# A change to a kernel

A Trainium2 kernel in raw Bass. Each change is traced through the code before it is run; then its result is given, and at the end why.

## The inputs

From the reference program:

~~~python
D_MODEL = 1024
BATCH = 1
SEQ = 256
DEPTH = 2
N_CONV_LAYERS = DEPTH // 2
N_MLA_LAYERS = DEPTH - N_CONV_LAYERS
CONV_WIDTH = 3
V_HEAD_DIM = 128
N_HEADS = D_MODEL // V_HEAD_DIM
QK_NOPE_DIM = 128
QK_ROPE_DIM = 64
KV_LORA_RANK = D_MODEL // 4
Q_LORA_RANK = 3 * D_MODEL // 8
D_FF = -(-8 * D_MODEL // (3 * 256)) * 256
ROPE_THETA = 10000.0
RMS_EPS = 1e-6
Q_BLOCK = 128
DEPTH_2 = 1
EPS = 1e-6
GRID_W = 64
D_MIX = D_MODEL
GLA_HEADS = 4
GLA_DK = 64
GLA_DV = 128
GLA_KEY_WIDTH = GLA_HEADS * GLA_DK
GLA_WIDTH = GLA_HEADS * GLA_DV
GLA_GATE_RANK = 16
GLA_GATE_NORM = 16.0
GLA_CHUNK = 64
ATT_HEADS = 8
ATT_KV_HEADS = 2
ATT_HEAD_DIM = 64
ATT_WIDTH = ATT_HEADS * ATT_HEAD_DIM
ATT_KV_WIDTH = ATT_KV_HEADS * ATT_HEAD_DIM
N_GROUPS = 8
EXPERTS_PER_GROUP = 8
N_EXPERTS = N_GROUPS * EXPERTS_PER_GROUP
TOP_K = 2
D_EXPERT = 512
MOE_BLOCK = 128
D_IN = 2336
_drawn_inputs = setup_inputs
def setup_inputs(seed=0):
    out = dict(first_inputs(seed))
    for name, value in second_inputs(seed + 1).items():
        if name != "x":
            out[name + "_2"] = value
    return out
def setup_inputs(seed=0):
    import zlib
    import numpy as np
    out = dict(_drawn_inputs(seed))
    spreads = {}
    factors = {'conv_ffn_norm_g': 3.571,
     'kv_norm_g': 6.471,
     'kv_latent_norm_g': 5.748,
     'mla_norm_g': 8.0,
     'mla_q_norm_g': 8.0,
     'mla_ffn_norm_g': 3.34,
     'gla_up_fwd_bias_2': 3.766,
     'gla_up_bwd_bias_2': 4.036,
     'gla_out_gain_2': 4.461,
     'q_norm_gain_2': 3.543,
     'k_norm_gain_2': 4.444,
     'att_out_gain_2': 4.831,
     'norm2_gain_2': 2.947,
     'b_group_2': 8.0,
     'b_expert_2': 7.219,
     'final_gain_2': 2.826}
    for name, (base, spread) in spreads.items():
        noise = np.random.default_rng([zlib.crc32(name.encode()), seed]).standard_normal(out[name].shape)
        drawn = base * np.exp(spread * noise) if base else spread * noise
        out[name] = __import__('jax').numpy.asarray(drawn.astype(out[name].dtype))
    for name, factor in factors.items():
        out[name] = (out[name] * factor).astype(out[name].dtype)
    return out
~~~

## The kernel

This version passes the check below. Parts that the changes do not touch are left out, as marked.

~~~python
import concourse.bass as bass
from concourse import mybir
import numpy as np
F32 = mybir.dt.float32
F32R = mybir.dt.float32r
I32 = mybir.dt.int32
U32 = mybir.dt.uint32
ALU = mybir.AluOpType
ACT = mybir.ActivationFunctionType
AX = mybir.AxisListType.X
P = 128
T = 256
TT = T // P
D = 1024
KD = D // P
# ... lines 16 to 19 left out
HEADS = 8
NOPE = 128
ROPE = 64
# ... lines 23 to 27 left out
AH, AKV, AD = 8, 2, 64
NG, EPG = 8, 8
NE = NG * EPG
DE = 512
CAP = 32
QUAD = P // CAP
BIG_NEG = -3.0e38
UNIT = 2048
# ... lines 36 to 41 stand in the diff
U_CONV = 0
N_CONV = 4 * JC
# ... lines 44 to 50 left out
U_WOUT = U_WIN + N_WIN
# ... lines 52 to 55 left out
for _name, _n in (("conv_norm", 8), ("conv_w", 24), ("ffn1_norm", 8), ("kv_norm", 8), ("mla_norm", 8),
                  ("ffn2_norm", 8), ("norm1", 8), ("kv_latent", 2), ("q_norm", 3), ("att_out", 4),
                  ("up_f_bias", 2), ("up_b_bias", 2), ("gla_out", 1), ("final_norm", 8), ("norm2", 8)):
    ROWS[_name] = _at
    _at += _n
NROWS = _at
# ... lines 62 to 68 stand in the diff
NCONST = _at
N_EYE = CONST["iota"][0]
def shape_constants():
    c = np.zeros((P, NCONST), np.float32)
    def put(name, a):
        at, n = CONST[name]
        c[:, at:at + n] = a
    p = np.arange(P)
    put("ident", np.eye(P))
    put("iota", np.arange(64)[None, :] + 0 * p[:, None])
    put("before", p[:, None] < p[None, :])
    put("ones", 1.0)
    tri = np.where(p[None, :] <= p[:, None], 0.0, BIG_NEG)
    put("causal", np.concatenate([tri, np.zeros((P, P)), tri], axis=1))
# ... lines 83 to 89 stand in the diff
        row, col = (t // 64).astype(np.float32), (t % 64).astype(np.float32)
        ang = np.concatenate([row[:, None] * inv, col[:, None] * inv], axis=1).astype(np.float32)
        at = CONST["ax_cos"][0] + 32 * tt
        c[:, at:at + 32] = np.cos(ang)
        at = CONST["ax_sin"][0] + 32 * tt
        c[:, at:at + 32] = np.sin(ang)
    freq = np.float32(10000.0) ** (-np.arange(0, 64, 2, dtype=np.float32) / np.float32(64))
    put("freq", freq[None, :] + 0 * p[:, None])
    put("half", -0.5)
    return c
def program(nc, a, consts_d, out):
    sems, chained = {}, {}
    def s(name):
        name = chained.get(name, name)
        if name not in sems:
            sems[name] = nc.alloc_semaphore(name)
        return sems[name]
    stages = {}
    for kind, runs in (
# ... lines 109 to 117 left out
            ("hi", [("cvx", 4), ("ffn1x", 4), ("mlaq", 4), ("mlax", 4), ("cq", 2), ("cl", 1), ("ffn2x", 4), ("n1x", 4), ("og", 2),
                    ("mo", 2)]),
            ("lo", [("cvx", 4), ("ffn1x", 4), ("mlaq", 4), ("mlax", 4), ("cq", 2), ("cl", 1), ("ffn2x", 4), ("n1x", 4), ("og", 2),
                    ("mo", 2)]),
            ("h", [("cv", 3), ("ffn1", 3), ("mla", 3), ("ffn2", 3), ("mix", 3)])):
        base = 0
# ... lines 124 to 130 left out
        base = 0
# ... lines 132 to 135 left out
        sem, base = stages.get(name, (name, 0))
        return s(sem), base + n
    def sb(name, shape, dt=F32):
        return nc.alloc_sbuf_tensor(name, shape, dt)
    kept_slot = sb("kept_slot", [P, 2, UNIT])
    assert nc.lookup_mloc(kept_slot).addr == KEPT_AT
    ring = sb("ring", [P, RAW + 2 * SPLIT, UNIT])
    raw = ring[:, 0:RAW, :]
    w_split = nc.alloc_sbuf_tensor_at("w_split", [P, SPLIT, 2, UNIT], F32R, offset=RING_AT + RAW * UNIT * 4)
    assert nc.lookup_mloc(ring).addr == RING_AT
# ... lines 146 to 167 stand in the diff
          for q, name in enumerate(("oT_hi", "oT_lo"))]
    def const(name):
        at, n = CONST[name]
        return cst[:, at:at + n]
    ident = const("ident")
    def col(name, i=0):
        return pcol[:, ROWS[name] + i:ROWS[name] + i + 1]
    def wk(at, n):
        assert at + n <= WORK
        return work[:, at:at + n]
    def bank(b, n=512, at=0):
        return ps[:, b, at:at + n]
    def num(u, i=None):
        return u if i is None else i * RAW + u
    def load(sp, u, unit, i=None):
        src, n = unit
# ... lines 184 to 186 left out
    def load_pair(sp, q, unit):
# ... lines 188 to 191 left out
        sp.dma_start(ring[:, pair_at(q) + 1, :], unit[0]).then_inc(s(f"raw_full{(U_WOUT + q) % RAW}"), 16)
    def pair_hi(act, q):
        u = U_WOUT + q
        act.wait_ge(s(f"raw_full{u % RAW}"), 16 * (u // RAW + 1))
        act.activation(w_pair[:, pair_at(q), :], ring[:, pair_at(q) + 1, :], ACT.Copy).then_inc(s("hi_done"), 1)
    def pair_lo(dve, q):
        dve.wait_ge(s("hi_done"), U_WOUT + q + 1)
        dve.tensor_tensor(w_pair[:, pair_at(q) + 1, :], ring[:, pair_at(q) + 1, :], w_pair[:, pair_at(q), :].bitcast(F32), ALU.subtract)\
            .then_inc(s("raw_read"), 1)
    def split_hi(act, u, n, i=None):
# ... lines 202 to 205 left out
        act.activation(w_split[:, u % SPLIT, 0, 0:n], raw[:, u % RAW, 0:n], ACT.Copy).then_inc(s("hi_done"), 1)
    def split_lo(dve, u, n, i=None):
        dve.wait_ge(s("hi_done"), num(u + 1, i))
        dve.tensor_tensor(w_split[:, u % SPLIT, 1, 0:n], raw[:, u % RAW, 0:n],
                          w_split[:, u % SPLIT, 0, 0:n].bitcast(F32), ALU.subtract).then_inc(s("raw_read"), 1)
    def lo_half(dve, u, half):
        n = size[u] // 2
        at = slice(n * half, n * half + n)
        dve.wait_ge(s("hi_done"), u + 1)
        return dve.tensor_tensor(w_split[:, u % SPLIT, 1, at], raw[:, u % RAW, at], w_split[:, u % SPLIT, 0, at].bitcast(F32), ALU.subtract)
    def first_hi(act):
        half = UNIT // 2
        act.wait_ge(s("first_half"), 16)
        act.activation(w_split[:, 0, 0, 0:half], raw[:, 0, 0:half], ACT.Copy).then_inc(s("first_hi"), 1)
        act.wait_ge(s("raw_full0"), 16)
        act.activation(w_split[:, 0, 0, half:UNIT], raw[:, 0, half:UNIT], ACT.Copy).then_inc(s("hi_done"), 1)
# ... lines 222 to 231 left out
    def weights(u, k, c):
# ... lines 233 to 235 left out
        return (w_split[:, v, 0, 0:k * c].rearrange("p (k c) -> p k c", k=k),
                w_split[:, v, 1, 0:k * c].rearrange("p (k c) -> p k c", k=k))
    def passes(pe, out_ap, stat_hi, stat_lo, mov_hi, mov_lo, first, last):
        pe.matmul(out_ap, stat_hi, mov_hi, start=first, stop=False, skip_group_check=True)
        pe.matmul(out_ap, stat_hi, mov_lo, start=False, stop=False, skip_group_check=True)
        return pe.matmul(out_ap, stat_lo, mov_hi, start=False, stop=last, skip_group_check=True)
# ... lines 242 to 244 left out
    def by_channel(pe, u, out_bank, x, i=None, ready=None, halves=False):
        if halves:
            pe.wait_ge(s("first_lo"), 1)
        else:
            unit_ready(pe, u, i)
        hi, lo = weights(u, KD, 256)
        for f in range(2):
            for k in range(KD):
                if halves and f == 0 and k == KD // 2:
                    unit_ready(pe, u, i)
                if ready is not None and f == 0 and k % 2 == 0:
                    pe.wait_ge(*mark(ready, k // 2 + 1))
                last = passes(pe, bank(out_bank, T, f * T), hi[:, k, f * P:(f + 1) * P], lo[:, k, f * P:(f + 1) * P],
                              x[0][:, k, :], x[1][:, k, :], k == 0, k == KD - 1)
        last.then_inc(s("used"), 1)
    def by_token(pe, u, outs, x, chunks, k, c, n, first, last_unit, cols=None, i=None, between=None, ready=None, tiles=range(TT)):
        unit_ready(pe, u, i)
        hi, lo = weights(u, k, c)
        for tt in tiles:
            for part in range(len(outs[tt])):
                for q, ch in enumerate(chunks):
                    if ready is not None and tt == 0 and part == 0 and q % 2 == 0:
                        pe.wait_ge(*mark(ready, ch // 2 + 1))
                    cs = slice(part * n, part * n + n) if cols is None else cols
                    last = passes(pe, outs[tt][part], x[0][:, ch, tt * P:(tt + 1) * P], x[1][:, ch, tt * P:(tt + 1) * P],
                                  hi[:, q, cs], lo[:, q, cs], first and q == 0, last_unit and q == len(chunks) - 1)
                if between is not None and (tt, part) in ((0, 1), (1, 0)):
                    last.then_inc(s("all_acc"), 1)
                    if tt:
                        between()
        return last
    xT = (xT_hi, xT_lo)
    xS = (xS_hi, xS_lo)
    ACC = [[bank(4), bank(5)], [bank(6), bank(7)]]
    def clear_acc(pe, prev=None):
        if prev is not None:
            pe.wait_ge(*mark(f"{prev}_h", 3))
        for tt in range(TT):
            for part in range(2):
                pe.matmul(ACC[tt][part][:, 0:P], zeros[:, :], zeros[:, :], start=True, stop=False, skip_group_check=True)
# ... lines 285 to 297 left out
    for j in range(JC):
        for q in range(4):
            size[4 * j + q] = UNIT
    for u in range(U_FFN1, U_MLA):
        size[u] = UNIT
    for q, (_, n) in enumerate(mla_units):
        size[U_MLA + q] = n
    for u in range(U_FFN2, U_WIN):
        size[u] = UNIT
    for q, (_, n) in enumerate(win_units):
        size[U_WIN + q] = n
    for q in range(4):
        size[U_WOUT + q] = UNIT
# ... lines 311 to 314 left out
    zeros = sb("zeros", [P, P], F32R)
    sel = sb("sel", [P, TT, P])
# ... lines 317 to 334 left out
        for tt in range(TT):
# ... lines 336 to 341 left out
        for tt in range(TT):
# ... lines 343 to 350 left out
        for tt in range(TT):
# ... lines 352 to 354 left out
        for tt in range(TT):
# ... lines 356 to 391 left out
    def both_rstd_pool(pool, tag, at=4):
# ... lines 393 to 397 left out
        for tt in range(TT):
# ... lines 399 to 402 left out
        for tt in range(TT):
            last = pe.matmul(bank(b, P, P * tt), const("ones"), sel[:, tt, :], start=True, stop=True, skip_group_check=True)
        last.then_inc(s("rstd_T"), 1)
    def rstd_rows_out(dve, tag, b):
        dve.wait_ge(s("rstd_T"), rb_turns[tag])
        dve.tensor_copy(rb[:, :], bank(b, T)).then_inc(s("rb"), 1)
    def rb2(n):
        return rb[:, None, :].broadcast_to([P, n, T])
    def operand_act(act, tag, psum_tag, banks, gain, dst, first=0, at=0, also=None):
        for b, (pb, n) in enumerate(banks):
            act.wait_ge(*mark(psum_tag, at + b + 1))
            if also is not None:
                act.wait_ge(*mark(also, b + 1))
            for q in range(n):
                k = first + 2 * b + q
                last = act.activation(dst[0][:, k, :], bank(pb, T, q * T), ACT.Copy, scale=gain(2 * b + q))
            last.then_inc(s("all_hi"), 1)
    def operand_dve(dve, tag, banks, gain, dst, first=0):
        for b, (pb, n) in enumerate(banks):
            dve.wait_ge(*mark(f"{tag}_hi", b + 1))
            for q in range(n):
                k = first + 2 * b + q
                last = dve.scalar_tensor_tensor(dst[1][:, k, :], bank(pb, T, q * T), gain(2 * b + q),
                                                dst[0][:, k, :].bitcast(F32), ALU.mult, ALU.subtract)
            last.then_inc(s("all_lo"), 1)
    NORM_BANKS = [(0, 2), (1, 2), (2, 2), (3, 2)]
# ... lines 429 to 437 left out
    def parameter_columns(pe, part, b):
# ... lines 439 to 443 left out
        pe.transpose(bank(b, n), work[0:n, ROW_AT + P * part:ROW_AT + P * part + P], ident[0:n, 0:n]).then_inc(s("pcol_T"), 1)
# ... lines 445 to 478 left out
        last = by_token(pe, u, ACC, (aT_hi[:, j % 2], aT_lo[:, j % 2]), [0, 1], 2, D, 512, False, j == JC - 1,
                        between=first_rows(pe, "cv", "ffn1") if j == JC - 1 else None)
        last.then_inc(s("used"), 1)
    def conv_act(act):
# ... lines 483 to 488 left out
        for j in range(JC):
# ... lines 490 to 499 left out
            act.activation(wk(CV, 512), bank(conv_bank(j, 0)), ACT.Copy).then_inc(s("cv_c"), 1)
# ... lines 501 to 513 left out
    def conv_dve(dve):
# ... lines 515 to 523 left out
        for j in range(JC):
# ... lines 525 to 554 left out
            if j == ROWS_AT:
# ... lines 556 to 559 left out
                dve.tensor_tensor(gain, gain, pcol[:, ROWS["final_norm"]:ROWS["final_norm"] + KD], ALU.mult).then_inc(s("norm1_gain"), 1)
# ... lines 561 to 570 left out
    def ffn_pe(pe, n, base):
        t = f"ffn{n}"
        prev, after = (("cv", "mla"), ("mla", "n1"))[n - 1]
        other_rows(pe, prev, t)
        def up(u, parity, i=None, ready=None):
# ... lines 576 to 580 left out
            if ready is not None:
                pe.wait_ge(s("rb"), rb_turns[t])
# ... lines 583 to 587 left out
        up(base, 0, ready=f"{t}x_lo")
# ... lines 589 to 602 left out
        def a_hi(slot_j, jj, used, i=None):
# ... lines 604 to 620 left out
    def ffn_dve(dve, n, base, gain, prev):
# ... lines 622 to 628 left out
        dve.wait_ge(s("rb"), rb_turns[t])
# ... lines 630 to 688 left out
        for tt in range(TT):
# ... lines 690 to 705 left out
    def halves_rope(dve, x, dst, tt, groups):
# ... lines 707 to 714 left out
        dve.tensor_tensor(dst[:, :, 0:32], t[0], t[1], ALU.subtract)
        dve_step(dve, dve.tensor_tensor(dst[:, :, 32:64], t[2], t[3], ALU.add))
    def mla_pe(pe):
        u = U_MLA
        other_rows(pe, "ffn1", "mla")
        for q in range(2):
            by_token(pe, u + q, [[bank(4, QR)], [bank(5, QR)]], xS, range(4 * q, 4 * q + 4), 4, QR, QR,
                     q == 0, q == 1, ready="mlaq_lo").then_inc(s("used"), 1)
        def latents(q):
            by_token(pe, u + 2 + q, [[bank(6, 320)], [bank(7, 320)]], xT, range(4 * q, 4 * q + 4), 4, 320, 320,
                     q == 0, q == 1, ready="mlax_lo").then_inc(s("used"), 1)
        latents(0)
        pe.wait_ge(s("latents"), 1)
        for c in range(3):
            for tt in range(TT):
                last = pe.transpose(bank(2 + c // 2, P, (c % 2) * T + tt * P), wk(CQ + QR * tt + c * P, P), ident)
            if c:
                last.then_inc(s("lat_T"), 1)
        latents(1)
        def plain_queries(unit, b, heads):
            unit_ready(pe, unit)
            hi, lo = weights(unit, 3, NOPE * heads)
# ... lines 737 to 743 stand in the diff
            hi, lo = weights(unit, 3, ROPE * HEADS)
# ... lines 745 to 751 stand in the diff
            hi, lo = weights(unit, 2, 1024)
            for hh in range(4):
                for k in range(2):
                    cs = slice(256 * hh, 256 * hh + NOPE)
                    last = passes(pe, bank(b + hh // 2, T, (hh % 2) * T), hi[:, k, cs], lo[:, k, cs], xT_hi[:, 6 + k, :], xT_lo[:, 6 + k, :],
                                  k == 0, k == 1)
            last.then_inc(s("keys"), 1)
        def values(unit, units):
            hi, lo = weights(unit, 2, 1024)
            for tt in range(TT):
                for k in range(2):
                    ts = slice(tt * P, tt * P + P)
                    m = [w[:, k, :].rearrange("p (h c) -> p h c", c=256)[:, :, NOPE:256] for w in (hi, lo)]
                    last = passes(pe, bank(6 + tt).rearrange("p (h c) -> p h c", c=VD), xT_hi[:, 6 + k, ts], xT_lo[:, 6 + k, ts],
# ... lines 766 to 773 left out
        def scores(t):
# ... lines 775 to 777 left out
            for tt in range(TT):
# ... lines 779 to 781 left out
                pe.matmul(o, work[:, QN + qs.start:QN + qs.stop], wk(KN + T * t, n), start=True, stop=False, skip_group_check=True)
                last = pe.matmul(o, work[r, QPT + T * (t // 2) + P * tt:QPT + T * (t // 2) + P * tt + P],
                                 work[r, KPT:KPT + n], start=False, stop=True, skip_group_check=True)
            last.then_inc(s("scores"), 1)
        def head(t):
# ... lines 787 to 796 left out
            if t >= 2:
# ... lines 798 to 803 left out
                pe.matmul(bank(3, T, o), wk(VV + VD * v, VD), pt[:, 0:T], start=True, stop=False, skip_group_check=True)
                pe.matmul(bank(3, P, o + P), wk(VV + 1024 + VD * v, VD), pt[:, T:384], start=False, stop=True, skip_group_check=True)\
# ... lines 806 to 812 stand in the diff
        pe.wait_ge(*mark("cq_lo", 2))
        plain_queries(u + 4, 0, 4).then_inc(s("used"), 1)
# ... lines 815 to 819 left out
        last.then_inc(s("lat_T"), 1)
        for tt in range(TT):
            last = pe.transpose(bank(3, P, tt * P), wk(KPE + P * tt, P), ident)
        last.then_inc(s("lat_T"), 1)
# ... lines 824 to 853 left out
    def mla_act(act):
        u = U_MLA
        squares_act(act, "ffn1", "mla", 0)
        operand_act(act, "mlaq", "mla_T", NORM_BANKS, lambda k: col("mla_norm", k), xS)
        squares_act(act, "ffn1", "mla", 1)
        ahead_hi(act, u - 1)
        operand_act(act, "mlax", "mla_T", NORM_BANKS, lambda k: col("kv_norm", k), xT, also="mlaq_lo")
# ... lines 861 to 864 left out
                last = act.activation(wk(2048 + 512 * tt, n), bank(b + tt, n), ACT.Square, scale=small[:, 4 + tt:5 + tt], accum_out=small[:, at + tt:at + tt + 1])
            last.then_inc(s("all_ssq"), 1)
# ... lines 867 to 873 stand in the diff
        act.wait_ge(*mark("latkv_ssq", 1))
        ahead_hi(act, u + 3)
        def queries_read(done, first, heads, b):
            act.wait_ge(*done)
            act.activation(wk(QN + T * first, T * heads), ps[:, b:b + heads // 2, :].rearrange("p b n -> p (b n)"), ACT.Copy).then_inc(s("qn_read"), 1)
        def keys_read(q, b):
            act.wait_ge(s("keys"), q + 1)
            act.activation(wk(KN + 1024 * q, 1024), ps[:, b:b + 2, :].rearrange("p b n -> p (b n)"), ACT.Copy).then_inc(s("kn_read"), 1)
        def rotated_read(half):
            act.wait_ge(s("qpe_T"), half + 1)
            act.activation(wk(QPT + 512 * half, 512), bank(half), ACT.Copy).then_inc(s("qpt"), 1)
        def head(t):
            if t < HEADS:
# ... lines 887 to 890 left out
                for tt, (c0, n) in enumerate(((0, P), (P, T))):
# ... lines 892 to 894 left out
            if 1 <= t <= HEADS:
# ... lines 896 to 898 left out
                    act.wait_ge(s("att"), v - 1)
                act.activation(wk(PT + 384 * (v % 2), 384), bank(2, 384), ACT.Copy).then_inc(s("pt_read"), 1)
# ... lines 901 to 907 stand in the diff
        act.wait_ge(s("lat_T"), 4)
        act.activation(wk(KPT, T), bank(3, T), ACT.Copy).then_inc(s("kpt"), 1)
# ... lines 910 to 931 left out
    def mla_dve(dve):
        u = U_MLA
        add_sums(dve, u, "ffn1", u + 1)
        operand_dve(dve, "mlaq", NORM_BANKS, lambda k: col("mla_norm", k), xS)
        ahead_lo(dve, u - 1)
        operand_dve(dve, "mlax", NORM_BANKS, lambda k: col("kv_norm", k), xT)
# ... lines 938 to 941 left out
        for tt in range(TT):
            last = dve.tensor_scalar(wk(CQ + QR * tt, QR), bank(4 + tt, QR), small[:, 14 + tt:15 + tt], small[:, 4 + tt:5 + tt],
# ... lines 944 to 950 stand in the diff
        for tt in range(TT):
            dve.tensor_scalar(wk(CL + 256 * tt, 256), bank(6 + tt, KVR), small[:, 18 + tt:19 + tt], small[:, 4 + tt:5 + tt],
# ... lines 953 to 956 left out
        for tt in range(TT):
# ... lines 958 to 966 left out
        def values_read(unit, q):
            dve.wait_ge(s("used"), unit + 1)
# ... lines 969 to 981 left out
        def head(t):
# ... lines 983 to 989 left out
                dve.tensor_scalar(pb[:, 0:P], pb[:, 0:P], small[:, m + 6:m + 7], None, ALU.mult)
                dve.tensor_scalar(pb[:, P:384], pb[:, P:384], small[:, m + 7:m + 8], None, ALU.mult).then_inc(s("probs"), 1)
# ... lines 992 to 998 stand in the diff
        operand_dve(dve, "cl", [(2, 2)], lambda k: col("kv_latent", k), xT, first=6)
        dve.wait_ge(s("used"), u + 6)
# ... lines 1001 to 1019 left out
        ahead_lo(dve, u + 11)
    GROW = 9216
# ... lines 1022 to 1028 stand in the diff
        for tt in range(TT):
            dve.tensor_tensor(h[:, tt, :], h[:, tt, :], wk(GROW, D), ALU.mult).then_inc(s("gained"), 1)
        dve.wait_ge(*mark("end1_rstd", 1))
# ... lines 1032 to 1035 left out
        for tt in range(TT):
            dve.tensor_scalar(h[:, tt, :], h[:, tt, :], small[:, 4 + tt:5 + tt], None, ALU.mult).then_inc(s("normed_h"), 1)
        dve.wait_ge(*mark("n1_rstd", 1))
        dve_step(dve, dve.tensor_tensor(small[:, SCALES:SCALES + 2], small[:, 24:26], small[:, 4:6], ALU.mult))
        rstd_rows_dve(dve, "n1", SCALES)
# ... lines 1041 to 1047 stand in the diff
            act.activation(wk(D * tt, D), h[:, tt, :], ACT.Square, accum_out=small[:, 6 + tt:7 + tt]).then_inc(s("all_ssq"), 1)
    def end1_pool(pool):
# ... lines 1050 to 1052 left out
    GQ, GK, GV, SG, ZT, QK, AV = 2048, 2560, 3072, 4096, 5120, 5632, 6912
# ... lines 1054 to 1062 left out
    REF = (CH // 2 - 1, CH // 2)
    LAST = (CH - 1, 0)
# ... lines 1065 to 1075 stand in the diff
        unit_ready(pe, u + 3)
        hi, lo = weights(u + 3, KD, 160)
# ... lines 1078 to 1093 stand in the diff
        halves(8, 4, 0)
        pe.wait_ge(s("qk"), 1)
# ... lines 1096 to 1101 left out
        for tt in range(TT):
# ... lines 1103 to 1106 left out
    def gla_scores_pe(pe):
        pe.wait_ge(*mark("qe_ke", 1))
        pe.wait_ge(*mark("sg_read", 1))
        for d in range(2):
            for n in range(NCH):
                for r in range(2):
                    for par in range(2):
# ... lines 1114 to 1117 left out
                        last = pe.matmul(ps[half, 6 + par, c:c + CH], work[rows, A[1] + at:A[1] + at + CH],
                                         work[rows, A[0] + at:A[0] + at + CH], start=True, stop=True, skip_group_check=True)
# ... lines 1120 to 1146 left out
        for tt in range(TT):
# ... lines 1148 to 1167 left out
        for tt in range(TT):
# ... lines 1169 to 1175 left out
    def win_act(act):
# ... lines 1177 to 1180 left out
        act.wait_ge(s("rb"), rb_turns["n1"])
        for tt in range(TT):
# ... lines 1183 to 1202 left out
        for tt in range(TT):
# ... lines 1204 to 1209 left out
        act.activation(wk(KT, T), bank(2, T), ACT.Copy).then_inc(s("akt"), 1)
# ... lines 1211 to 1217 left out
        for tt in range(TT):
# ... lines 1219 to 1222 left out
    def qk_squares_dve(dve):
        parts = [(A[5], 0, 1024), (A[6], 1024, 256)]
        dve.wait_ge(*mark("qk_read", 1))
        for at, first, n in parts:
# ... lines 1227 to 1229 left out
        for at, first, n in parts:
# ... lines 1231 to 1233 left out
        dve.tensor_scalar(small[:, 170:190], small[:, 88:108], 1.0 / AD, EPS, ALU.mult, ALU.add).then_inc(s("all_mean"), 1)
# ... lines 1235 to 1237 left out
    def rope_tabs_pool(pool):
        pool.wait_ge(s("rowp"), 16 * 4)
# ... lines 1240 to 1256 left out
        for tt in range(TT):
# ... lines 1258 to 1262 left out
        for tt in range(TT):
# ... lines 1264 to 1266 left out
    def qk_scaled_pool(pool):
        pool.wait_ge(*mark("qkn_rstd", 1))
        groups = wk(QK, 1280).rearrange("p (g c) -> p g c", c=AD)
        pool.tensor_tensor(groups, groups, small[:, 190:210][:, :, None].broadcast_to([P, 20, AD]), ALU.mult).then_inc(s("qk"), 1)
    def win_dve(dve):
# ... lines 1272 to 1278 left out
        dve.wait_ge(s("rb"), rb_turns["n1"])
        dve.wait_ge(s("used"), u + 4)
        dve.tensor_tensor(work[0:16, ZT:ZT + 512].rearrange("p (z t) -> p z t", z=2), ps[0:16, 6, :].rearrange("p (z t) -> p z t", z=2),
                          rb[0:16, None, :].broadcast_to([16, 2, T]), ALU.mult).then_inc(s("zt"), 1)
# ... lines 1283 to 1333 left out
    def gla_masked_dve(dve):
        dve.wait_ge(s("mask_room"), 1)
        dve.wait_ge(*mark("gscores", 1))
        for d in range(2):
            for half in range(2):
                rows = slice(64 * half, 64 * half + 64)
                at = CONST["keep_b" if d else "keep_f"][0]
                mask = cst[rows, at:at + 64].bitcast(U32)[:, None, :].broadcast_to([64, 4, 64])
                for par in range(2):
                    dst = work[rows, A[(3, 7)[d]]:A[(3, 7)[d]] + 1024].rearrange("p (g c) -> p g c", c=2 * P)[:, :, par * P + 64 * half:par * P + 64 * half + 64]
# ... lines 1344 to 1346 left out
    def gla_states_dve(dve):
# ... lines 1348 to 1351 left out
        for q in range(3):
            for d in range(2):
                n = q + 1 if d == 0 else 2 - q
                m = n - 1 if d == 0 else n + 1
                for r in range(2):
# ... lines 1357 to 1359 left out
                    else:
                        prev = wk(A[(5, 8)[d]] + 256 * (m - 1 if d == 0 else m) + DV * r, DV)
                        at = A[2] + 512 * d + T * r + CH * m + LAST[d]
                        last = dve.scalar_tensor_tensor(dst, prev, work[:, at:at + 1], added(d, m, r), ALU.mult, ALU.add)
# ... lines 1364 to 1366 left out
    def gla_sum_dve(dve):
        dve.wait_ge(*mark("past_read", 1))
        dve.wait_ge(*mark("own", 1))
        for tt in range(TT):
            for par in range(2):
                o = lambda v: v.rearrange("p (r q c) -> p r q c", q=2, c=DV)[:, :, par, :]
# ... lines 1373 to 1381 stand in the diff
    def gqa_pe(pe):
        def scores(t):
            c, par = slot(t)
            rows = slice(64 * par, 64 * par + 64)
            for tt in range(TT):
                last = pe.matmul(bank(t % 2, T, T * tt), xw(QT, 1024)[rows, T * c + P * tt:T * c + P * tt + P],
                                 work[rows, KT:KT + T], start=True, stop=True, skip_group_check=True)
            last.then_inc(s("ascores"), 1)
        def turned(v):
            if v:
                pe.wait_ge(s("apt_read"), v)
            for kk in range(TT):
                for tt in range(TT):
                    last = pe.transpose(bank(P_BANK, P, T * kk + P * tt), xw(PB2 + 512 * (v % 2) + T * tt + P * kk, P), ident)
            last.then_inc(s("aprobs_T"), 1)
        def weighted(v):
# ... lines 1398 to 1400 left out
            for tt in range(TT):
                for kk in range(TT):
                    last = pe.matmul(bank(O_BANK, AD, T * tt + AD * (v % 4)), xw(PT2 + 512 * (v % 2) + T * kk + P * tt, P),
                                     wk(AV + P * kk + AD * (v // 4), AD), start=kk == 0, stop=kk == 1, skip_group_check=True)
            last.then_inc(s("aatt"), 1)
        def w_out(q):
            by_token(pe, U_WOUT + q, ACC, oT, [2 * q, 2 * q + 1], 2, D, 512, q == 0, q == 3,
                     between=first_rows(pe, "mix", "n2") if q == 3 else None).then_inc(s("used"), 1)
        def part_out(q, tt, part):
            unit_ready(pe, U_WOUT + q)
            hi, lo = weights(U_WOUT + q, 2, D)
            cs = slice(512 * part, 512 * part + 512)
            for i, ch in enumerate((2 * q, 2 * q + 1)):
                last = passes(pe, ACC[tt][part], oT[0][:, ch, tt * P:(tt + 1) * P], oT[1][:, ch, tt * P:(tt + 1) * P],
                              hi[:, i, cs], lo[:, i, cs], q == i == 0, False)
            return last
        def turned_on():
            pe.wait_ge(s("on"), 1)
            for c in range(4):
                for tt in range(TT):
                    last = pe.transpose(bank(ON_BANK + c // 2, P, (c % 2) * T + P * tt), xw(ON + 512 * tt + P * c, P), ident)
# ... lines 1422 to 1461 left out
        for tt in range(TT):
# ... lines 1463 to 1465 left out
    def gqa_act(act):
        for t in range(AH + 1):
# ... lines 1468 to 1477 left out
            if t == 4:
                act.wait_ge(*mark("past", 1))
                act.activation(blk(0), ps[:, 6:8, :].rearrange("p b n -> p (b n)"), ACT.Copy).then_inc(s("past_read"), 1)
            if t >= 1:
# ... lines 1482 to 1485 left out
                act.activation(xw(PT2 + 512 * (v % 2), 512), bank(P_BANK), ACT.Copy).then_inc(s("apt_read"), 1)
            if t >= 7:
                pair_hi(act, t - 6)
            if t == 1:
                act.wait_ge(*mark("kl_T", 1))
                act.activation(blk(6), ps[:, 4:6, :].rearrange("p b n -> p (b n)"), ACT.Copy).then_inc(s("klt"), 1)
# ... lines 1492 to 1500 left out
        for tt in range(TT):
# ... lines 1502 to 1504 left out
    def gqa_dve(dve):
# ... lines 1506 to 1525 left out
        for t in range(AH):
# ... lines 1527 to 1529 left out
            dve.tensor_scalar(small[:, m:m + 2], small[:, 210 + 2 * t:212 + 2 * t], -(AD ** -0.5), None, ALU.mult).then_inc(s("amax"), 1)
# ... lines 1531 to 1549 left out
        for tt in range(TT):
# ... lines 1551 to 1622 left out
        for tt in range(TT):
# ... lines 1624 to 1627 left out
        for tt in range(TT):
# ... lines 1629 to 1631 left out
    def router_dve(dve):
# ... lines 1633 to 1683 left out
        def gates(tt):
# ... lines 1685 to 1687 left out
            dve.tensor_tensor(at(30), at(17), at(16), ALU.subtract).then_inc(s("vdiff"), 1)
# ... lines 1689 to 1703 left out
    def by_tile(at, n=1):
        return small[:, 0:80].rearrange("p (t c) -> p t c", c=40)[:, :, at:at + n]
    def choices_dve(dve):
# ... lines 1707 to 1713 left out
        for tt in range(TT):
            last = dve.tensor_scalar(wk(GATE + NE * tt, NE), wk(ONE + 128 * tt, NE), by_tile(36)[:, tt, :], None, ALU.mult)
        dve_step(dve, last)
        for tt in range(TT):
# ... lines 1718 to 1728 left out
        dve.tensor_copy(rounds_i[:, :], small[:, 141:142]).then_inc(s("rounds"), 1)
    T_BANK, X_BANK = 2, 3
    def round_count(eng):
        return eng.value_load(rounds_i[0:1, 0:1], min_val=1, max_val=T // CAP)
# ... lines 1733 to 1746 left out
    assert LOOPS * LOOP + FIRST_STEP == NE - 2 and LOOP == QUAD
    assert LOOP_DOUBLES % IN_RING == 0 and APART < RING_FROM
# ... lines 1749 to 1763 left out
    def slot_of(d):
# ... lines 1765 to 1768 left out
            at = (U_MOE + 2 * (0, 1, 5).index(k)) % RAW
            return ring[:, at:at + 2, :]
# ... lines 1771 to 1777 stand in the diff
    def apart_chunk(k):
        at = (wk(XT2, D), wk(XT2 + D, D), frow[:, :], late_consts[:, :])[k]
# ... lines 1780 to 1791 left out
    def moe_sp(sp):
# ... lines 1793 to 1820 left out
        def one_round(r):
# ... lines 1822 to 1838 left out
            sp.dma_start(frow[:, :], a["final_gain_2"][None, :].broadcast_to([P, D])).then_inc(s("rows_loaded"), 16)
# ... lines 1840 to 1845 left out
            for half, sem in ((0, landed(DOUBLES - 1)), (1, s("moe_last"))):
                sp.dma_start(slot_of(DOUBLES - 1)[:, half, :], a["moe_units"][DOUBLES - 1, :, UNIT * half:UNIT * half + UNIT]).then_inc(sem, 16)
# ... lines 1848 to 1967 left out
    def moe_act(act):
# ... lines 1969 to 1975 left out
        def gu_out(at, d, par):
            act.wait_ge(s("moe_read"), doubles_before(at, d + 2))
            act.activation(wk(GU, BLK), bank(par, BLK), ACT.Copy).then_inc(s("gu_read"), 1)
# ... lines 1979 to 1983 left out
        def y_out(at, d, par, b):
            act.wait_ge(s("moe_read"), doubles_before(at, d + 1))
            act.activation(wk(YS + BLK * par, BLK), bank(b, BLK), ACT.Copy).then_inc(s("y_out"), 1)
# ... lines 1987 to 2012 left out
        def last_out(done):
            act.wait_ge(s("moe_read"), done * DOUBLES)
            act.activation(wk(YS + BLK, BLK), bank(0, BLK), ACT.Copy).then_inc(s("y_out"), 1)
# ... lines 2016 to 2024 left out
        def column(at, e, tt, n=1):
# ... lines 2026 to 2088 left out
    def end_act(act, n):
        act.wait_ge(s("combined"), n + 1)
        for tt in range(TT):
# ... lines 2092 to 2097 left out
        act.activation(h[:, 1, HALF:D], h[:, 1, HALF:D], ACT.Copy, scale=small[:, 7:8]).then_inc(s("result_act"), 1)
# ... lines 2099 to 2101 left out
        for tt in range(TT):
            pool.wait_ge(*mark("end_mean", tt + 1))
            pool.tensor_tensor(small[:, 6 + tt:7 + tt], small[:, 4 + tt:5 + tt], const("half")[:, 0:1], ALU.pow).then_inc(s("all_rstd"), 1)
    def end_dve(dve, n):
        def gained(part):
            dve.tensor_tensor(part_of(h[:, 1, :], part), part_sums(1, part), part_of(frow[:, :], part), ALU.mult).then_inc(s("gained_out"), 1)
# ... lines 2108 to 2110 left out
        def first_rows_out(part):
            return dve.scalar_tensor_tensor(part_of(h[:, 0, :], part), part_sums(0, part), small[:, 6:7], part_of(frow[:, :], part),
# ... lines 2113 to 2122 left out
        mean(1)
        first_rows_out(1).then_inc(s("result"), 1)
# ... lines 2125 to 2131 stand in the diff
    pos_i = sb("pos_i", [P, TT], I32)
    top_i = sb("top_i", [P, 32], U32)
    frow_at = nc.lookup_mloc(rb).addr
    spare = sb("spare", [P, (frow_at + 4 * D - nc.lookup_mloc(top_i).addr - 128) // 4])
    frow = nc.alloc_sbuf_tensor_at("frow", [P, D], F32, offset=frow_at)
    with nc.Block() as block:
        def load_rows(eng, names):
            for name, src in names:
                v = a[src]
                v = v.rearrange({1: "(k p) -> k p", 2: "a (k p) -> (a k) p", 3: "a b (k p) -> (a b k) p"}[len(v.shape)], p=P)
# ... lines 2142 to 2144 left out
                eng.dma_start(work[row:row + v.shape[0], at:at + P], v).then_inc(s("first_params" if first else "params"), 16)
        @block.sync
        def _(sp):
            for tt in range(TT):
                sp.dma_start(h[:, tt, :], a["x"][0, P * tt:P * tt + P, :]).then_inc(s(f"h_loaded{tt}"), 16)
            first, half = conv_unit(CONV_ORDER[0], 0)[0], UNIT // 2
            sp.dma_start(raw[:, 0, 0:half], first[:, 0:half]).then_inc(s("first_half"), 16)
            sp.dma_start(raw[:, 0, half:UNIT], first[:, half:UNIT]).then_inc(s("raw_full0"), 16)
# ... lines 2153 to 2160 left out
            for base, n, units, first in ((U_FFN1, 1, mla_units, U_MLA), (U_FFN2, 2, win_units, U_WIN)):
# ... lines 2162 to 2170 left out
                for q, unit in enumerate(units):
                    load(sp, first + q, unit)
# ... lines 2173 to 2180 left out
        def _(pool):
# ... lines 2182 to 2186 left out
            with nc.allow_non_contiguous_dma(reason="256 words"):
                pool.dma_start(pos_i[:, :], a["positions"][0].rearrange("(t p) -> p t", p=P)).then_inc(s("params"), 16)
            pool.dma_start(up[:, 0, :], a["gla_up_fwd_2"][0]).then_inc(s("params"), 16)
            pool.dma_start(up[:, 1, :], a["gla_up_bwd_2"][0]).then_inc(s("params"), 16)
            pool.dma_start(wr[:, :, 0:NG], rows_by_chunk(a["w_group_2"][0])).then_inc(s("params"), 16)
            pool.dma_start(wr[:, :, NG:NG + NE], rows_by_chunk(a["w_expert_2"][0])).then_inc(s("params"), 16)
            for at, n, src in ((0, AD, "q_norm_gain_2"), (AD, AD, "k_norm_gain_2"), (2 * AD, NG, "b_group_2"),
                               (2 * AD + NG, NE, "b_expert_2")):
                pool.dma_start(rowp[:, at:at + n], a[src].broadcast_to([P, n])).then_inc(s("rowp"), 16)
# ... lines 2196 to 2256 left out
def packed_weights(v):
# ... lines 2258 to 2279 left out
    up = np.stack([v[name][0].reshape(NE, 4, 2, P, DE).transpose(0, 1, 3, 2, 4) for name in ("w_gate_2", "w_up_2")], axis=4)
    up = up.reshape(NE, 2, 2, P, UNIT).transpose(0, 1, 3, 2, 4).reshape(NE, 2, P, 2 * UNIT)
# ... lines 2282 to 2312 left out
~~~

## The check

Each version is built for the chip and then run in the instruction-level simulator with its race detector on. The run must end, and the outputs must be finite and agree with the reference within bounds. A version can fail by a data race, a semaphore race, a deadlock, NaN or inf, wrong values, a read of memory that it has not written, or a refusal by the build. The simulator fills memory that was never written with NaN and refuses most reads of bytes that still belong to an earlier tile.

## Change 1, to the kernel above

~~~diff
--- before.py
+++ after.py
@@ -36,6 +36,7 @@
 RAW = 6
 SPLIT = 3
 RING = RAW + 2 * SPLIT
+APART_BYTES = (192, 128)
 SCRATCH = 2048
 KEPT_AT = SCRATCH + 128
 RING_AT = KEPT_AT + 2 * UNIT * 4
@@ -62,7 +63,7 @@
 CONST = {}
 _at = 0
 for _name, _n in (("ident", 128), ("half", 2), ("iota", 64), ("before", 128), ("ones", 128), ("causal", 384),
-                  ("keep_f", 64), ("keep_b", 64), ("fold", 64), ("ax_cos", 64), ("ax_sin", 64),
+                  ("keep_f", 64), ("keep_b", 64), ("ax_cos", 64), ("ax_sin", 64),
                   ("freq", 32)):
     CONST[_name] = (_at, _n)
     _at += _n
@@ -83,7 +84,6 @@
     s, q = p[:, None] % 64, np.arange(64)[None, :]
     put("keep_f", s <= q)
     put("keep_b", s >= q)
-    put("fold", s == q)
     inv = np.float32(10000.0) ** (-np.arange(0, 32, 2, dtype=np.float32) / np.float32(32))
     for tt in range(TT):
         t = tt * P + p
@@ -146,22 +146,32 @@
     w_pair = nc.alloc_sbuf_tensor_at("w_pair", [P, RING, UNIT], F32R, offset=RING_AT)
     def pair_at(q):
         return ((U_MOE + 2) % RAW, (U_MOE + 4) % RAW, RAW + 2 * (U_WOUT % SPLIT), RAW + 2 * ((U_WOUT + 1) % SPLIT))[q]
-    x_slots = sb("x_slots", [P, 4, UNIT])
+    WORK = 14336
+    work = sb("work", [P, WORK])
+    x_still = sb("x_still", [P, 2 * UNIT])
+    rounds_i = sb("rounds_i", [P, 1], I32)
+    x_gap = sb("x_gap", [P, (APART_BYTES[0] - 32) // 4])
+    x_moving = sb("x_moving", [P, 2 * UNIT + APART_BYTES[1] // 4])
+    def halves_of(names, x, shift=0):
+        at = nc.lookup_mloc(x).addr + shift
+        return [nc.alloc_sbuf_tensor_at(name, [P, KD, T], F32R, offset=at + 4 * UNIT * q) for q, name in enumerate(names)]
+    xS_hi, xS_lo = halves_of(("xS_hi", "xS_lo"), x_still)
+    xT_hi, xT_lo = halves_of(("xT_hi", "xT_lo"), x_moving)
+    xU_hi, xU_lo = halves_of(("xU_hi", "xU_lo"), x_moving, APART_BYTES[1])
+    def place_of(x):
+        return nc.lookup_mloc(x).addr % 512
+    assert place_of(x_still) == place_of(work) == place_of(w_split)
+    assert (place_of(x_moving) - place_of(w_split)) % 512 == APART_BYTES[0]
+    aT_hi = xS_hi[:, 0:4, :].rearrange("p (s f) t -> p s f t", s=2)
+    aT_lo = xS_lo[:, 0:4, :].rearrange("p (s f) t -> p s f t", s=2)
+    h = sb("h", [P, TT, D])
+    small = sb("small", [P, 256])
     cst = sb("cst", [P, NCONST])
     wr = sb("wr", [P, KD, NG + NE])
     behind = -(-(nc.lookup_mloc(cst).addr + 4 * CONST["causal"][0]) // 32) * 32
     assert nc.lookup_mloc(wr).addr + 4 * KD * (NG + NE) >= behind + 4 * D
     late_consts = nc.alloc_sbuf_tensor_at("late_consts", [P, D], F32, offset=behind)
     pcol = sb("pcol", [P, NROWS])
-    h = sb("h", [P, TT, D])
-    at = nc.lookup_mloc(x_slots).addr
-    xT_hi, xT_lo, xS_hi, xS_lo = (nc.alloc_sbuf_tensor_at(name, [P, KD, T], F32R, offset=at + 4 * UNIT * q)
-                                  for q, name in enumerate(("xT_hi", "xT_lo", "xS_hi", "xS_lo")))
-    aT_hi = xS_hi[:, 0:4, :].rearrange("p (s f) t -> p s f t", s=2)
-    aT_lo = xS_lo[:, 0:4, :].rearrange("p (s f) t -> p s f t", s=2)
-    small = sb("small", [P, 256])
-    WORK = 14336
-    work = sb("work", [P, WORK])
     ps = nc.alloc_psum_tensor("ps", [P, 8, 512], F32)
     OUT_AT = WORK - 2 * KD * T
     oT = [nc.alloc_sbuf_tensor_at(name, [P, KD, T], F32R, offset=nc.lookup_mloc(work).addr + 4 * (OUT_AT + KD * T * q))
@@ -737,7 +747,7 @@
             for hh in range(heads):
                 for k in range(3):
                     cs = slice(NOPE * hh, NOPE * hh + NOPE)
-                    last = passes(pe, bank(b + hh // 2, T, (hh % 2) * T), hi[:, k, cs], lo[:, k, cs], xS_hi[:, k, :], xS_lo[:, k, :], k == 0, k == 2)
+                    last = passes(pe, bank(b + hh // 2, T, (hh % 2) * T), hi[:, k, cs], lo[:, k, cs], xT_hi[:, k, :], xT_lo[:, k, :], k == 0, k == 2)
             return last
         def rotary_queries(unit, b):
             unit_ready(pe, unit)
@@ -745,7 +755,7 @@
             for tt in range(TT):
                 for k in range(3):
                     ts = slice(tt * P, tt * P + P)
-                    last = passes(pe, bank(b + tt), xS_hi[:, k, ts], xS_lo[:, k, ts], hi[:, k, :], lo[:, k, :], k == 0, k == 2)
+                    last = passes(pe, bank(b + tt), xT_hi[:, k, ts], xT_lo[:, k, ts], hi[:, k, :], lo[:, k, :], k == 0, k == 2)
             last.then_inc(s("used"), 1)
         def keys(unit, b):
             unit_ready(pe, unit)
@@ -806,7 +816,7 @@
                     .then_inc(s("att"), 1)
         def out_unit(q, tiles=range(TT)):
             pe.wait_ge(s("at_lo"), 2 * q + 2)
-            last = by_token(pe, u + 10 + q, ACC, xT, [2 * q, 2 * q + 1], 2, D, 512, q == 0, q == 3,
+            last = by_token(pe, u + 10 + q, ACC, xS, [2 * q, 2 * q + 1], 2, D, 512, q == 0, q == 3,
                             between=first_rows(pe, "mla", "ffn2") if q == 3 else None, tiles=tiles)
             if tiles[-1] == TT - 1:
                 last.then_inc(s("used"), 1)
@@ -867,7 +877,7 @@
         ahead_hi(act, u)
         latent_squares(u + 2, 4, QR, 8)
         ahead_hi(act, u + 1)
-        operand_act(act, "cq", "lat_T", [(2, 2), (3, 1)], lambda k: col("q_norm", k), xS)
+        operand_act(act, "cq", "lat_T", [(2, 2), (3, 1)], lambda k: col("q_norm", k), xT)
         ahead_hi(act, u + 2)
         act.wait_ge(*mark("latq_ssq", 1))
         latent_squares(u + 4, 6, KVR, 10)
@@ -901,7 +911,7 @@
             if t >= 2:
                 v = t - 2
                 act.wait_ge(s("att"), v + 1)
-                act.activation(xT_hi[:, v, :], bank(3, T, T * (v % 2)), ACT.Copy).then_inc(s("at_hi"), 1)
+                act.activation(xS_hi[:, v, :], bank(3, T, T * (v % 2)), ACT.Copy).then_inc(s("at_hi"), 1)
         ahead_hi(act, u + 4)
         queries_read((s("used"), u + 5), 0, 4, 0)
         operand_act(act, "cl", "lat_T", [(2, 2)], lambda k: col("kv_latent", k), xT, first=6, at=2)
@@ -944,7 +954,7 @@
                                      ALU.mult, ALU.mult)
         last.then_inc(s("latents"), 1)
         ahead_lo(dve, u + 1)
-        operand_dve(dve, "cq", [(2, 2), (3, 1)], lambda k: col("q_norm", k), xS)
+        operand_dve(dve, "cq", [(2, 2), (3, 1)], lambda k: col("q_norm", k), xT)
         ahead_lo(dve, u + 2)
         dve.wait_ge(*mark("latkv_ssq", 1))
         rstd_dve(dve, "latkv", [(10, 2, KVR)], 16, 2)
@@ -992,7 +1002,7 @@
             if t >= 2:
                 v = t - 2
                 dve.wait_ge(s("at_hi"), v + 1)
-                dve.tensor_tensor(xT_lo[:, v, :], bank(3, T, T * (v % 2)), xT_hi[:, v, :].bitcast(F32), ALU.subtract)\
+                dve.tensor_tensor(xS_lo[:, v, :], bank(3, T, T * (v % 2)), xS_hi[:, v, :].bitcast(F32), ALU.subtract)\
                     .then_inc(s("at_lo"), 1)
         ahead_lo(dve, u + 3)
         ahead_lo(dve, u + 4)
@@ -1022,7 +1032,7 @@
     SCALES = 26
     def end1_dve(dve):
         add_sums(dve, U_WIN, "ffn2", U_WIN + 1)
-        operand_dve(dve, "n1x", NORM_BANKS, lambda k: col("norm1", k), xT)
+        operand_dve(dve, "n1x", NORM_BANKS, lambda k: col("norm1", k), xU)
         dve.wait_ge(s("grow"), 16)
         dve.wait_ge(*mark("end1_ssq", 2))
         dve.tensor_scalar(small[:, 2:4], small[:, 0:2], 1.0 / D, EPS, ALU.mult, ALU.add).then_inc(s("all_mean"), 1)
@@ -1041,7 +1051,7 @@
     def end1_act(act):
         squares_act(act, "ffn2", "end1", 0)
         act.wait_ge(s("norm1_gain"), 1)
-        operand_act(act, "n1x", "n1_T", NORM_BANKS, lambda k: col("norm1", k), xT)
+        operand_act(act, "n1x", "n1_T", NORM_BANKS, lambda k: col("norm1", k), xU)
         squares_act(act, "ffn2", "end1", 1)
         for tt in range(TT):
             act.wait_ge(s("gained"), tt + 1)
@@ -1065,11 +1075,11 @@
     def win_pe(pe):
         u = U_WIN
         other_rows(pe, "ffn2", "n1")
-        by_token(pe, u, [[bank(7, 256, 256 * tt)] for tt in range(TT)], xT, range(KD), KD, 256, 256, True, True, ready="n1x_lo")\
+        by_token(pe, u, [[bank(7, 256, 256 * tt)] for tt in range(TT)], xU, range(KD), KD, 256, 256, True, True, ready="n1x_lo")\
             .then_inc(s("used"), 1)
         def halves(unit, b, q):
             outs = [[bank(b + tt, 256, 256 * q)] for tt in range(TT)]
-            by_token(pe, u + unit, outs, xT, range(KD), KD, 256, 256, True, True).then_inc(s("used"), 1)
+            by_token(pe, u + unit, outs, xU, range(KD), KD, 256, 256, True, True).then_inc(s("used"), 1)
         halves(1, 4, 0)
         rstd_rows_pe(pe, "n1", 0)
         halves(2, 4, 1)
@@ -1078,16 +1088,16 @@
         for z in range(2):
             for k in range(KD):
                 last = passes(pe, bank(6, T, T * z), hi[:, k, 16 * z:16 * z + P], lo[:, k, 16 * z:16 * z + P],
-                              xT_hi[:, k, :], xT_lo[:, k, :], k == 0, k == KD - 1)
+                              xU_hi[:, k, :], xU_lo[:, k, :], k == 0, k == KD - 1)
         last.then_inc(s("used"), 1)
-        by_channel(pe, u + 4, 2, xT)
+        by_channel(pe, u + 4, 2, xU)
         pe.wait_ge(*mark("zt", 1))
         for d in range(2):
             for r in range(2):
                 last = pe.matmul(bank(d, T, T * r), up[0:16, d, P * r:P * r + P], work[0:16, ZT + T * d:ZT + T * d + T],
                                  start=True, stop=True, skip_group_check=True)
         last.then_inc(s("logits"), 1)
-        by_channel(pe, u + 5, 3, xT)
+        by_channel(pe, u + 5, 3, xU)
         pe.wait_ge(*mark("qk_read", 1))
         halves(6, 6, 0)
         halves(7, 6, 1)
@@ -1373,9 +1383,9 @@
                 last = dve.tensor_tensor(o(wk(OSUM + 512 * tt, 512)), o(bank(4 + tt)),
                                          wk(A[0] + 512 * par + 256 * tt, 256).rearrange("p (r c) -> p r c", c=DV), ALU.add)
             last.then_inc(s("osum"), 1)
-    QT, KT, PB2, PT2, OA, ON = 4096, ZT, 5120, 6144, 7168, 4096
+    QT, KT, PB2, PT2, OA, ON = 0, ZT, 1024, 2048, 3072, 0
     def xw(at, n):
-        return x_slots[:, :, :].rearrange("p s n -> p (s n)")[:, at:at + n]
+        return x_still[:, at:at + n]
     def slot(hd):
         return hd % 4, hd // 4
     P_BANK, O_BANK, OG_BANK, ON_BANK = 2, 3, 4, 0
@@ -1771,7 +1781,7 @@
         if k in (2, 9):
             return wk(0 if k == 2 else OUT_AT, 2 * UNIT).rearrange("p (u n) -> p u n", u=2)
         if k in (3, 4):
-            return x_slots[:, 2:4, :] if k == 4 else x_slots[:, 0:2, :]
+            return (x_still if k == 4 else x_moving)[:, 0:2 * UNIT].rearrange("p (u n) -> p u n", u=2)
         at = RAW + 2 * ((U_WOUT + 1 + k - 6) % SPLIT)
         return ring[:, at:at + 2, :]
     APART_LOADS = 3
@@ -2125,7 +2135,6 @@
         dve.wait_ge(s("gained_out"), 2)
         dve.wait_ge(*mark("end_rstd", 2))
         dve.tensor_scalar(h[:, 1, 0:HALF], h[:, 1, 0:HALF], small[:, 7:8], None, ALU.mult).then_inc(s("result"), 1)
-    rounds_i = sb("rounds_i", [P, 1], I32)
     rb = sb("rb", [P, T])
     up = sb("up", [16, 2, 256])
     rowp = sb("rowp", [P, 2 * AD + NG + NE])
~~~

### Trace

1. The diff, hunk by hunk.
- `APART_BYTES = (192, 128)` is added.
- Const `fold` (64 words) leaves `CONST` and its `put` goes.
- `x_slots` becomes `x_still` (`xS`) and `x_moving` (`xT`, plus `xU` shifted 128 bytes). `work`, `h`, `small` and `rounds_i` move, `x_gap` is new, and place asserts are added.
- Plain and rotary queries read `xT` chunks 0..2.
- `out_unit` reads `xS`.
- `cq` hi and lo are written to `xT`. Attention hi and lo are written to `xS`.
- `n1x` hi and lo go to `xU`, and all printed `win_pe` reads use `xU`.
- `QT, PB2, PT2, OA, ON` drop by 4096 and `xw` indexes `x_still`.
- `slot_of` 3 and 4 return `x_moving` and `x_still`. The late `rounds_i` allocation goes.

2. Addresses, with 32-byte padding.
- `KEPT_AT` = 2048+128 = 2176. `RING_AT` = 2176+16384 = 18560. `ring` is 12*8192 = 98304 and ends at 116864. `w_split` = 18560+49152 = 67712.
- `work` 116864 +57344 → `x_still` 174208 +16384 → `rounds_i` 190592 +32 → `x_gap` 190624 +160 → `x_moving` 190784 +16512 → `h` 207296 +8192 → `small` 215488 +1024 → `cst` 216512.
- Mod 512: `x_still`, `work` and `w_split` all give 128. `x_moving` gives 320, and 320-128 = 192. Both asserts hold.

3. Does the total still fit?
- NCONST = 128+2+64+128+128+384+64+64+64+64+32 = 1122 words, 4488 bytes, padded to 4512 → `wr` 221024 +2304 → `pcol` 223328 (102 rows, 408, padded to 416) → 223744.
- `zeros` 512 → 224256. `sel` 1024 → 225280 = `rb`.
- `rb` 1024, `up` 2048, `rowp` 800, `pos_i` 32 and `top_i` 128 make 4032. `spare` = 4096-4032 = 64. The end is 225280+4096 = 229376, exactly 224 KiB.
- Against the old layout: +160 gap, +128 shift, -256 for `fold`, so +32 bytes. The old end was 229344.
- It fits to the byte if the left-out lines near `sel` allocate nothing. Those lines are not printed, so a small doubt remains.

4. Does any code still ask for `const("fold")`? Printed users of the constants name ident, half, ones, keep_f/keep_b, causal and iota. `N_EYE` takes iota's offset, which is ahead of `fold`. No printed line uses `fold`; left-out lines cannot be checked.

5. `late_consts`.
- causal starts at word 450, so `behind` = roundup(216512+1800) = 218336, ending at 222432. The assert compares 223328 >= 222432, true.
- Its overlap with `wr` grows from 1152 to 1408 bytes, that is from chunks 0..3 to part of chunk 4 (288 bytes a chunk).
- The guarding wait is left out. The old overlap already needed router reads to be finished for both token tiles, and only a wait inside the chunk loop would tell chunk 3 from chunk 4.

6. `cq` into `xT`: does it overwrite `mlax` operands still being read?
- PE order is `latents(0)`, wait `latents`, transposes with `lat_T` 1 and 2, then `latents(1)`.
- `latents(0)` reads chunks 0..3 for both tiles. `latents(1)` reads `range(4, 8)`.
- `operand_act(act, "cq", "lat_T", [(2, 2), (3, 1)], ..., xT)` writes k = 0,1 after lat_T 1 and k = 2 after lat_T 2. The Trainium skill's TensorE page says matmuls start and complete in program order, so an increment on a later transpose covers the reads of `latents(0)`.
- The writes 0..2 and the concurrent reads 4..7 are disjoint. DVE's lo half waits for `cq_hi`, so it inherits the order.

7. `cl` into `xT` with `first=6`: it writes chunks 6 and 7 after lat_T mark 3, which PE raises in program order after `latents(1)`. Chunks 0..2 keep the queries' operand. Keys and values read `6 + k`; queries read k = 0..2, after `cq_lo` 2. Nothing else printed in the MLA phase writes `xT`, since attention now goes elsewhere.

8. Attention into `xS`.
- The first trip t=2 writes chunk 0, after `att` 1. t=5 writes chunk 3 and t=9 writes chunk 7.
- The earlier reads of `xS` are units u and u+1 (`mlaq`), before every head in PE order, so `att` covers them. The old `cq` readers of `xS` are moved, and both query functions in print now name `xT`.
- `out_unit(q)` waits `at_lo` 2q+2: q=0 needs chunks 0,1 and q=3 needs 8 increments for chunks 6,7. Each `at_lo` follows its `at_hi`, so both halves are there.

9. Is `aT` (`xS` chunks 0..3) a new hazard with `out_unit`? FFN2 fills `aT` from its own up products, which PE computes after `mla_pe` has issued every `out_unit`. In-order matmuls retire the `xS` reads first. The writer's exact wait is in left-out lines, but the data it consumes comes from those later matmuls. After FFN1, the `mlaq` writes to `xS` are unchanged.

10. `ffn2x` into `xT`: the last `xT` readers are now queries, keys and values, earlier than before. That order is looser than the old one, where `out_unit` itself read `xT`.

11. `xU` against `xT`.
- `xU_hi` covers bytes 128..8320 of `x_moving` and so crosses the first 128 bytes of `xT_lo`. `xU_lo` ends at 16512, the allocation's size.
- Writes wait on `n1_T`. Those transposes come with or after FFN2's last down unit, past all up matmuls reading `xT`. `xU_hi` and `xU_lo` do not overlap each other.
- Readers: `by_token` unit 0 with `ready="n1x_lo"`, `halves`, the z loop and both `by_channel` calls all name `xU`. No printed reader in that phase still names `xT` at the old place.

12. GQA area. The old offset 4096 in `x_slots` was slot 2, the start of `xS`. The new offset 0 in `x_still` is the same data. PT2 2048 + 2*512 = 3072 = OA, and OA+1024 = 4096 = the width. ON = QT as before.

13. MoE slots. k=4 maps to `x_still` (old slots 2:4). k=3 maps to `x_moving[:, 0:4096]` (old 0:2), overlapping `xU` where it formerly overlapped `xT`, so the same readers must retire. Neither reaches `rounds_i` at 190592, the first byte past `x_still`. `frow` begins at `rb` and does not cover `rounds_i` either.

14. Weighing. No fault is established. The riskiest new access is `cq` into `xT` while `latents(1)` is outstanding, closed by the chunk ranges 0..2 against `range(4 * q, 4 * q + 4)` and the `lat_T` wait. What remains is the exact 229376-byte fit and possible unseen uses of `fold` or of `xT` in the input projections. The forecast is that the version passes.

Verdict before the run: it passes the check (chance of passing: 87 in 100).

### Result

The version was refused by the build.

~~~text
AssertionError: ran out of SBUF while allocating tensor spare (dt.float32[128, 16]); need 64B, have 32B (base=229312, top=229344)
  line 2319, in kernel: program(nc, aps, consts_d, out)
  line 2144, in program: spare = sb("spare", [P, (frow_at + 4 * D - nc.lookup_mloc(top_i).addr - 128) // 4])
  line 139, in sb: return nc.alloc_sbuf_tensor(name, shape, dt)
~~~

## Trying a fix

The message says that `spare` needs 64 bytes at base 229312, and allocation stops at top=229344, so 32 remain. Step 3's addresses agree (`rb` at 225280 plus 4032), but its limit of 229376 is 32 too high. The change adds 160 bytes in `x_gap` and 128 in `x_moving`; dropping `fold` returns 256. A repair must free 32 bytes and still meet the place asserts of `x_still` and `x_moving`. Padding supplies them: `cst` rounds 4488 to 4512 and `pcol` 408 to 416, while 4488 + 408 = 4896 is a multiple of 32. One shared allocation keeps `APART_BYTES`. Behind this refusal stands a second: `end1_dve`, `end1_act` and `win_pe` name `xU`, yet only the pairs `xT` and `xS` are bound, so `xU` needs its line beside them.

~~~diff
--- before.py
+++ after.py
@@ -167,10 +167,11 @@
     h = sb("h", [P, TT, D])
     small = sb("small", [P, 256])
-    cst = sb("cst", [P, NCONST])
+    pcol_cst = sb("pcol_cst", [P, NROWS + NCONST])
+    pcol = pcol_cst[:, 0:NROWS]
+    cst = pcol_cst[:, NROWS:NROWS + NCONST]
     wr = sb("wr", [P, KD, NG + NE])
-    behind = -(-(nc.lookup_mloc(cst).addr + 4 * CONST["causal"][0]) // 32) * 32
+    behind = -(-(nc.lookup_mloc(pcol_cst).addr + 4 * (NROWS + CONST["causal"][0])) // 32) * 32
     assert nc.lookup_mloc(wr).addr + 4 * KD * (NG + NE) >= behind + 4 * D
     late_consts = nc.alloc_sbuf_tensor_at("late_consts", [P, D], F32, offset=behind)
-    pcol = sb("pcol", [P, NROWS])
     ps = nc.alloc_psum_tensor("ps", [P, 8, 512], F32)
     OUT_AT = WORK - 2 * KD * T
@@ -286,4 +287,5 @@
     xT = (xT_hi, xT_lo)
     xS = (xS_hi, xS_lo)
+    xU = (xU_hi, xU_lo)
     ACC = [[bank(4), bank(5)], [bank(6), bank(7)]]
     def clear_acc(pe, prev=None):
~~~

The joint block ends at 221408, `wr` at 223712, and `rb` starts at 225248, so `spare` begins at 229280 and ends at 229344, exactly the top. `late_consts` ends at 222816, inside `wr`, with the same 1408 bytes of overlap. `xU` is now bound like `xT` and `xS`. What remains is a fault at run time that the refusals hid, such as a race between `xU` and a late reader of `xT`; the trace's ordering argues against one. Chance of passing: 80 in 100.

The patched version passed the check.

The pass confirms that the joint block frees enough room and that nothing else in the patched version fails the check; the patched version was not run on a chip. The patch cures the fault and gives up no part of the change. It leaves no free byte at the top, and `cst` no longer starts on a 32-byte boundary. No run tested the `xU` line alone: no printed line of the change binds the name, and its need rests on no left-out line doing so.

## Why change 1 failed

An allocation by `nc.alloc_sbuf_tensor` must end at or below the builder's own top, which the message states and which lies below the physical partition size. Before the change the layout ended exactly there: it fitted, with nothing to spare, so any net growth was refused. The second rule is Python's: creating `xU_hi` and `xU_lo` binds no name `xU`, and before the change these operands used the bound pair `xT`.

On a chip. The build refuses this version, so no program exists and nothing reaches a chip.

The trace in hindsight. Step 3 summed correctly, then judged the total against "exactly 224 KiB" and concluded "It fits to the byte". That assumed every active byte can be allocated. The Trainium skill's SBUF page gives 224 KiB as the active size and about 208 KiB as usable after the DMA-descriptor scratch; step 3's layout already starts above `SCRATCH`, so that figure does not fix the top. The same step had the warning number, "The old end was 229344": nothing showed that growth past the passing end was safe. Only the message fixes the top.

Step 11 was incomplete independently of that limit. It says rightly that readers "name `xU`" but never asks what binds that name, and step 1 had already listed `xU` as if the diff created it. The printed tuples are `xT = (xT_hi, xT_lo)` and `xS = (xS_hi, xS_lo)`, and no line of the diff adds a third. That alone pointed to a build refusal before the run. Step 14 repeated the gap: its remaining doubts were the fit and unseen uses of `fold` or `xT`. The ordering argued in steps 6 to 8 agrees with the pass of the patched version.

To carry over. When a change to a nearly full SBUF layout adds bytes, compare the new end with the passing version's end, and do not take the physical 224 KiB as the builder's limit. When a diff switches operands to a new Python name, find the line that binds exactly that name, not just its parts.
